# A change to a kernel

A Trainium2 kernel in raw Bass. Each change is traced through the code before it is run; then its result is given, and at the end why.

## The inputs

From the reference program:

~~~python
D_MODEL = 1024
BATCH = 1
SEQ = 512
DEPTH = 1
GRID_W = 64
CTX_LEN = 256
N_MIXERS = 4
EPS = 1e-6
N_MOD = 6
FNET_GROUPS = 4
FNET_GROUP_DIM = D_MODEL // FNET_GROUPS
NA_HEADS = 16
NA_HEAD_DIM = D_MODEL // NA_HEADS
NA_WIN_ROWS = 8
NA_WIN_COLS = 16
SG_CHUNK = 128
SG_GROUPS = 4
SG_DIM = D_MODEL
SG_GROUP_DIM = SG_DIM // SG_GROUPS
ATT_HEADS = 16
ATT_KV_HEADS = 4
ATT_GROUP = ATT_HEADS // ATT_KV_HEADS
ATT_HEAD_DIM = D_MODEL // ATT_HEADS
ATT_Q_BLOCK = 128
ROPE_THETA = 10000.0
FFN_DIM = 2816
FFN_CONV = 3
CONV_WIDTH = D_MODEL
CONV_K = 3
RET_HEADS = 4
RET_QK_DIM = D_MODEL // RET_HEADS
RET_V_DIM = 2 * RET_QK_DIM
RET_QK = RET_HEADS * RET_QK_DIM
RET_V = RET_HEADS * RET_V_DIM
CHUNK = 128
ROPE_BASE = 10000.0
D_FF = -(-8 * D_MODEL // (3 * 256)) * 256
IN_SIZES = (CONV_WIDTH, CONV_WIDTH, CONV_WIDTH, RET_QK, RET_QK, RET_V, RET_V, D_MODEL, D_MODEL)
N_IN = sum(IN_SIZES)
_drawn_inputs = setup_inputs
def setup_inputs(seed=0):
    out = dict(first_inputs(seed))
    for name, value in second_inputs(seed + 1).items():
        if name != "x":
            out[name + "_2"] = value
    return out
def setup_inputs(seed=0):
    import zlib
    import numpy as np
    out = dict(_drawn_inputs(seed))
    spreads = {}
    factors = {'b_mod': 3.503,
     'g_norm_mix': 8.0,
     'g_norm_ffn': 6.199,
     'b_ffn_conv': 21.598,
     'g_ret_2': 3.775}
    for name, (base, spread) in spreads.items():
        noise = np.random.default_rng([zlib.crc32(name.encode()), seed]).standard_normal(out[name].shape)
        drawn = base * np.exp(spread * noise) if base else spread * noise
        out[name] = jnp.asarray(drawn.astype(out[name].dtype))
    for name, factor in factors.items():
        out[name] = (out[name] * factor).astype(out[name].dtype)
    return out
~~~

## The kernel

This version passes the check below. Parts that the changes do not touch are left out, as marked.

~~~python
from contextlib import ExitStack
import numpy as np
import concourse.bass as bass
from concourse import mybir
P = 128
D = 1024
T = 512
KT = D // P
TT = T // P
FF = 2816
FT = FF // P
GROUP = 256
HEADS, QK, V = 4, 256, 512
QT, VT = QK // P, V // P
EPS = 1e-6
PANEL = 8 * P
RAW, SPLIT = 4, 2
MOD_STEPS = 2
# ... lines 19 to 24 stand in the diff
PAIR = 2
OUT_POOL = 5
OUT_STORES = ((0, 2), (5, 6), (2, 5), (6, 8))
QUAD = 4
DOWN = FT // 2
REL = T + (TT - 1) * P
EIGHT = 6
SEVENS = FT - EIGHT
UP = 0
DN = [UP + PAIR * EIGHT, 0]
MIX = DN[0] + 2 * DOWN
EIGHT_GATES = 6
EIGHT_MIX = 6 + EIGHT_GATES
HEAD0 = MIX + EIGHT_MIX
KEPT = HEADS - 1
HEAD1 = HEAD0 + 2 * QT + VT + KT
HEADP = 2 * QT + VT + VT
HEAD3 = HEAD1 + (KEPT - 1) * HEADP
ROUT = HEAD3 + HEADP + VT
WO = ROUT + VT
DN[1] = WO + KT
SEVEN = [UP + PAIR * EIGHT, WO + KT, HEAD0]
START = [EIGHT, 0, 0, 0, 0]
STORES = KEPT * VT // PAIR
MIXES = (5 * KT - EIGHT_MIX) // PAIR + STORES
BASE = [0, SEVENS + MIXES, SEVENS, None, SEVENS + MIXES + FT]
LOADS = [16 * PAIR * n // RAW for n in (SEVENS, SEVENS + MIXES, SEVENS + MIXES + FT)]
MIX_PAIRS = []
for i in range(KT // 2 - 1):
    MIX_PAIRS += [("first", 2 + 2 * i), ("second", 2 + 2 * i), ("value", 2 + 2 * i), ("kept", i)]
MIX_PAIRS += [("gate", 6), ("kept", 3), ("gate", 8), ("kept", 4), ("gate", 10), ("kept", 5), ("gate", 12), ("gate", 14)]
NORMED = (3, 5, 6)
HALF = T // 2
HALVES = [slice(i * HALF, (i + 1) * HALF) for i in range(2)]
FNET_FULL = 4
FNET_TILES = [(m, slice(0, T)) for m in range(FNET_FULL)] + [(m, t_) for t_ in HALVES for m in range(FNET_FULL, KT)]
FNET_HALF = KT - FNET_FULL
FNET_RING = 6
FNET_BANKS = [2 + n % FNET_RING for n in range(len(FNET_TILES))]
FNET_LOADS = 16 * KT // RAW
FIRST = 2 * PAIR
S_FIRST = FT - 2 * PAIR
XC, GB, GC, WQ, WK, WV, GSW, GA, GR = np.cumsum([0, D, D, D, D, D, 2 * D, 2 * D, D]).tolist()
VECTORS = [("c", KT), ("b_mod", 6 * KT), ("g_norm_mix", KT),
           ("g_norm_ffn", KT), ("g_final", KT),
           ("w_ffn_conv", 3 * FT), ("b_ffn_conv", FT), ("g_mix_2", KT), ("w_conv_2", 3 * KT),
           ("g_ret_2", HEADS * VT), ("g_ffn_2", KT), ("g_final_2", KT)]
AT, _n = {}, 0
for _name, _count in VECTORS:
    AT[_name] = _n
    _n += _count
# ... lines 76 to 129 left out
def earlier(p, by=1):
# ... lines 131 to 149 left out
def tables():
# ... lines 151 to 160 left out
    made = {"identity": np.eye(P), "dft_tokens": dft_tokens, "dft_features": dft_features, "rope": rope, "relative": relative}
    return {n: np.ascontiguousarray(v.astype(np.float32)) for n, v in made.items()}
def build(nc, t, out):
# ... lines 164 to 168 left out
    with ctx:
        def sb(name, shape, dt=F32):
# ... lines 171 to 199 left out
        ones = sb("ones", [P, P])
        eps_ones = sb("eps_ones", [P, P])
        ps = ctx.enter_context(nc.psum_tensor("ps", [P, 8, T], F32))
# ... lines 203 to 216 left out
        identity = tmp[:, 0, 0:P]
# ... lines 218 to 364 left out
        consts_set = sem("consts_set")
        chain, act_chain = sem("chain"), sem("act_chain")
        silu_c_made, silu_row_made, silu_row_copied = sem("silu_c_made"), sem("silu_row_made"), sem("silu_row_copied")
# ... lines 368 to 396 left out
        gate_done, gate_scaled, gate_free = sem("gate_done"), sem("gate_scaled"), sem("gate_free")
        decay_args, decay_made = sem("decay_args"), sem("decay_made")
        qk_done, rot_step, rot_made, rot_hi_made, rot_ready = (
            sem(n) for n in ("qk_done", "rot_step", "rot_made", "rot_hi_made", "rot_ready"))
        v_done, v_summed, v_mean, v_hi_made, v_ready = (sem(n) for n in ("v_done", "v_summed", "v_mean", "v_hi_made", "v_ready"))
        s_done, s_decayed, s_hi_made, s_ready = (sem(n) for n in ("s_done", "s_decayed", "s_hi_made", "s_ready"))
        mid_done, mid_free, mid_added = sem("mid_done"), sem("mid_free"), sem("mid_added")
        o_done, o_squared, o_added, o_summed, o_std, o_rstd = (
            sem(n) for n in ("o_done", "o_squared", "o_added", "o_summed", "o_std", "o_rstd"))
        gsw_done, gsw_scaled, gsw_silu, o_gated, ret_made, ret_hi_made, ret_ready = (
            sem(n) for n in ("gsw_done", "gsw_scaled", "gsw_silu", "o_gated", "ret_made", "ret_hi_made", "ret_ready"))
        merge_hi_made, merge_ready = sem("merge_hi_made"), sem("merge_ready")
        wo_done, wo_free = sem("wo_done"), sem("wo_free")
        out_gained, out_made, out_made_pool = (
            [sem(f"{n}{i}") for i in range(2)] for n in ("out_gained", "out_made", "out_made_pool"))
        out_stored = sem("out_stored")
        block = ctx.enter_context(nc.Block())
        @block.sync
        def _(sp):
            def view(w, k):
                return w.rearrange("(k p) n -> p k n", k=k)
            w_up = view(t["w_ffn_up"], KT)
            w_in = view(t["w_in_2"], KT)
            w_out_r = t["w_r_out_2"].rearrange("(h k p) n -> p h k n", h=HEADS, k=VT)
            def panel(p, slot, src, blocks):
                if isinstance(p, int) and HEAD0 <= p < HEAD0 + RAW:
                    pair_free(pair_of(2, MIXES - 2 + (p - HEAD0) // PAIR), (p - HEAD0) % PAIR)
                else:
                    sp.wait_ge(split_done, p - RAW + 1)
                dst = raw[:, slot, :].rearrange("p (k n) -> p k n", k=blocks)
                sp.dma_start(dst, src).then_inc(raw_loaded[slot], 16)
            w_mod = t["w_mod_t"].rearrange("(c m p) k -> p c m k", c=6, m=KT)
            def shift_chunk(slots):
                for i in slots:
                    m = MOD_STEPS * i
                    sp.dma_start(mod_early[:, m:m + MOD_STEPS, :], w_mod[:, 0, m:m + MOD_STEPS, :]).then_inc(mod_early_loaded[i], 16)
            def mod_chunk(c, slots=range(MOD_SLOTS)):
                for i in slots:
                    m = MOD_STEPS * i
                    if c != 1:
                        sp.wait_ge(mod_step, mod_done(MOD_ORDER[MOD_ORDER.index(c) - 1], m + MOD_STEPS - 1))
                    sp.dma_start(modw[:, m:m + MOD_STEPS, :], w_mod[:, c, m:m + MOD_STEPS, :]).then_inc(modw_loaded[i], 16)
            def fnet_panel(m):
                slot = fnet_slot(m)
                sp.dma_start(raw[:, slot, :], t["w_fnet_panels"][m]).then_inc(raw_loaded[slot], 16)
            def dft_table(n):
                sp.dma_start(raw[:, n, :].rearrange("p (k n) -> p k n", k=2), view(t["dft_tokens"], TT)[:, 2 * n:2 * n + 2, :]
                             ).then_inc(dft_loaded[n], 16)
            def x_tile(a):
                sp.dma_start(x_tok[:, a, :], t["x"][a * P:(a + 1) * P, :]).then_inc(x_loaded[a], 16)
# ... lines 447 to 453 stand in the diff
            x_tile(3)
            mod_chunk(1, [0, 1])
            sp.dma_start(raw[:, 2, :].rearrange("p (k n) -> p k n", k=2), view(t["dft_features"], 2)).then_inc(dftd_loaded, 16)
            mod_chunk(1, [2, 3])
            shift_chunk([0, 1])
            fnet_panel(0)
            shift_chunk([2, 3])
            sp.wait_ge(dft_split, 2)
            fnet_panel(1)
            sp.wait_ge(dft_split, 4)
            fnet_panel(2)
            mod_chunk(2)
            sp.dma_start(cols[:, :], t["columns"][:, EARLY:]).then_inc(cols_loaded, 16)
            sp.dma_start(dec, t["decays"]).then_inc(cols_loaded, 16)
            sp.wait_ge(xr_made, TT)
            sp.wait_ge(xr_hi_made, TT)
            sp.dma_start(res[:, :, :], view(t["x_t"], KT)).then_inc(xt_loaded, 16)
            sp.wait_ge(fnet_split, 1)
            fnet_panel(4)
            sp.wait_ge(dft_split, TT + 1)
            sp.wait_ge(dc_step, DC_DONE)
            fnet_panel(3)
            mod_chunk(4, [0])
            sp.wait_ge(fnet_split, 2)
            fnet_panel(5)
            mod_chunk(4, [1])
            sp.wait_ge(fnet_split, 3)
            fnet_panel(6)
            mod_chunk(4, [2])
            sp.wait_ge(fnet_split, 4)
            fnet_panel(7)
            mod_chunk(4, [3])
            def up_panels(j, u):
                base = UP + PAIR * j
                slot = (UP + PAIR * u) % RAW
                g, v = w_up[:, :, ds(j * P, P)], w_up[:, :, ds(j * P + FF, P)]
                panel(base, slot, g, KT)
                panel(base + 1, (slot + 1) % RAW, v, KT)
            def first_panel(p):
                sp.wait_ge(fnet_split, 5 if p == 3 else p + 6)
                sp.dma_start(raw[:, p, :], t["w_up_first"][p]).then_inc(raw_loaded[p], 16)
            mod_chunk(3, [0, 1])
            first_panel(0)
            mod_chunk(3, [2])
            first_panel(1)
            mod_chunk(3, [3])
            first_panel(2)
            first_panel(3)
            def down_source(w_down, q, k):
                return view(w_down, FT)[:, 2 * k:2 * k + 2, q * QUAD * P:(q + 1) * QUAD * P]
# ... lines 504 to 577 left out
                                     ).then_inc(raw_loaded[slot], 16)
            mix_panels()
            def rel_table(h):
                if not isinstance(h, int) or h:
                    sp.wait_ge(s_decayed, h * TT)
                sp.dma_start(decay[:, :], t["relative"]).then_inc(rel_loaded, 16)
            def head_projections(h, base, b0):
                for u in range(2 * QT):
                    src = w_in[:, :, ds(h * QK + (WQ, WK)[u // QT] + (u % QT) * P, P)]
                    panel(base + u, (b0 + u) % RAW, src, KT)
                for u in range(VT):
                    src = w_in[:, 2 * u:2 * u + 2, ds(h * V + WV, V)]
                    panel(base + 2 * QT + u, (b0 + u) % RAW, src, 2)
            def head_gate(h, base, b0):
                for u in range(VT):
                    panel(base + u, (b0 + u) % RAW, w_in[:, :, ds(h * V + GSW + u * P, P)], KT)
            def ret_out(h, base, b0):
                for u in range(VT):
                    if isinstance(h, int):
                        src = w_out_r[:, h, :, 2 * u * P:2 * (u + 1) * P]
                    else:
                        src = w_out_r[:, ds(h, 1), :, 2 * u * P:2 * (u + 1) * P].rearrange("p h k n -> p (h k) n")
                    panel(base + u, (b0 + u) % RAW, src, VT)
            rel_table(0)
            head_projections(0, HEAD0, HEAD0)
            w_a = view(t["w_a_out_2"], KT)
            for m in range(KT):
                p = HEAD0 + 2 * QT + VT + m
                panel(p, p % RAW, w_a[:, :, m * P:(m + 1) * P], KT)
            with sp.Fori(1, KEPT) as h:
                base = h * HEADP + (HEAD1 - HEADP)
                rel_table(h)
                head_projections(h, base, HEAD1)
                ret_out(h - 1, base + 2 * QT + VT, HEAD1)
            rel_table(KEPT)
            head_projections(KEPT, HEAD3, HEAD3)
            ret_out(KEPT - 1, HEAD3 + 2 * QT + VT, HEAD3)
            head_gate(KEPT, HEAD3 + HEADP, HEAD3)
            ret_out(HEADS - 1, ROUT, ROUT)
            w_o = view(t["w_o_2"], KT)
            for m in range(KT):
                panel(WO + m, (WO + m) % RAW, w_o[:, :, m * P:(m + 1) * P], KT)
            seven_panels(1)
            down_units(1, "w_ff_down_2")
            sp.wait_ge(s_decayed, HEADS * TT)
            sp.dma_start(identity_late, t["identity"]).then_inc(rel_loaded, 16)
            for i in range(2):
                t_ = slice(i * HALF, (i + 1) * HALF)
                for m0, m1 in OUT_STORES:
                    if m0 < OUT_POOL:
                        sp.wait_ge(out_made[i], m1)
# ... lines 629 to 635 stand in the diff
            nc.gpsimd.memset(zero[:, :], 0.0).then_inc(consts_set, 1)
            nc.gpsimd.memset(eps[:, :], EPS).then_inc(consts_set, 1)
# ... lines 638 to 643 stand in the diff
            def fnet_lo(m):
                hi, lo = fnet_weights(m)
                pool.wait_ge(fnet_hi_made, m + 1)
                nc.gpsimd.tensor_tensor(lo, raw[:, fnet_slot(m), :], f32(hi), SUB).then_inc(fnet_split, 1)
            pool.wait_ge(dftd_hi_made, 1)
            nc.gpsimd.tensor_tensor(flat(wide_lo, S_DFTD), raw[:, 2, :], f32(flat(wide_hi, S_DFTD)), SUB).then_inc(dft_split, 1)
            pool.wait_ge(silu_row_copied, 1)
            for m in range(SHIFT_POOL):
                pool.wait_ge(mod_early_loaded[m // MOD_STEPS], 16)
                nc.gpsimd.tensor_tensor(mod_early[:, m, :], mod_early[:, m, :], rope_flat, MUL).then_inc(shift_product, 1)
            fnet_lo(0)
            for m in range(KT):
                pool.wait_ge(f_hi_made, m + 1)
                pool.wait_ge(mod_step, mod_done(0, SHIFT_POOL + m // 2))
                nc.gpsimd.tensor_tensor(act_lo[:, m, 1:], f_tile(m)[:, 1:], f32(act_hi[:, m, 1:]), SUB).then_inc(f_ready, 1)
            def first_split(p):
                hi, lo = first_weights(p)
                pool.wait_ge(hi_made, p + 1)
                nc.gpsimd.tensor_tensor(lo, raw[:, p, :], f32(hi), SUB).then_inc(split_done, 1)
            def fnet_add(n):
                t_ = FNET_TILES[n][1]
                pool.wait_ge(res_squared[0], n + 1)
                pool.wait_ge(squares_added[0], n - 1)
                nc.gpsimd.tensor_tensor(tmp[:, 0, t_], tmp[:, 0, t_], tmp[:, 1, t_], ADD).then_inc(squares_added[0], 1)
            for m in range(1, 6):
                fnet_lo(m)
            fnet_add(1)
            fnet_lo(6)
            fnet_lo(7)
            fnet_add(2)
            first_split(0)
            fnet_add(3)
            first_split(1)
            fnet_add(4)
            first_split(2)
            fnet_add(5)
            fnet_add(6)
            first_split(3)
            def split(p, slot, two, loads, used):
                pool.wait_ge(raw_loaded[slot], loads)
                pool.wait_ge(panel_used, used)
                nc.gpsimd.tensor_tensor(w_hi[:, two, 0:1], raw[:, slot, 0:1], zero[:, :], ADD)
                nc.gpsimd.tensor_scalar(w_hi[:, two, 1:], raw[:, slot, 1:], 1.0, 0.0, MUL, ADD).then_inc(hi_made, 1)
                pool.wait_ge(hi_made, p + 1)
                nc.gpsimd.tensor_tensor(w_lo[:, two, :], raw[:, slot, :], f32(w_hi[:, two, :]), SUB).then_inc(split_done, 1)
            for p in range(FIRST, SEVEN[0] - 2):
                split(p, p % RAW, p % SPLIT, FNET_LOADS + 16 + p // RAW * 16, p - FIRST + 1 if p < FIRST + SPLIT else p - SPLIT + 1)
            def add5(p):
                v = raw_pair(p)[1]
                raw_pair_loaded(pool, p, 1)
# ... lines 694 to 795 left out
                forms(2, 3)
                forms(3)
                pool.wait_ge(product_done, counted(PRODUCTS, unit[3], F6))
                std_split(f, 8, 0)
                add5(unit[4])
                std_split(f, 8, 1)
                add7(unit[4])
                forms(4, 5)
                forms(5)
                pool.wait_ge(product_done, counted(PRODUCTS, unit[5], F6))
                std_split(f, 11, 0)
                std_split(f, 11, 1)
            pool_periods(1, FT)
            pool_down(1)
            for i in range(2):
                t_ = slice(i * HALF, (i + 1) * HALF)
                for m in range(OUT_POOL, KT):
                    pool.wait_ge(out_gained[i], m - OUT_POOL + 1)
                    pool.wait_ge(norm_std[3], 2 * i + 2)
                    nc.gpsimd.tensor_tensor(gates[:, m, t_], gates[:, m, t_], tmp[:, 2, t_], MUL).then_inc(out_made_pool[i], 1)
        @block.tensor
        def _(pe):
            mm = nc.tensor.matmul
            def product(o, w, wl, a, al, start, stop, opens=False):
                ins = mm(o, w, a, start=start, stop=False)
                if opens:
                    ins.then_inc(panel_used, 1)
                mm(o, wl, a, start=False, stop=False)
                return mm(o, w, al, start=False, stop=stop)
            def w_block(two, b, n=P):
                hi, lo = two if isinstance(two, tuple) else (w_hi[:, two, :], w_lo[:, two, :])
                return hi[:, b * n:(b + 1) * n], lo[:, b * n:(b + 1) * n]
            def tile(o, p, two, a_hi, a_lo, ready=None, k=KT, part=0, parts=1, again=False, between=None):
                if part == 0 and p is not None:
                    pe.wait_ge(split_done, p + 1)
                opens = p is not None and not (isinstance(p, int) and p == 0) and part == 0 and not again
                for b in range(k):
                    if ready:
                        pe.wait_ge(ready[0], ready[1] + b + 1)
                    ins = product(o, *w_block(two, parts * b + part), a_hi[:, b, :], a_lo[:, b, :], b == 0, b == k - 1,
                                  opens=opens and b == 0)
                    if between and b == between[0]:
                        between[1]()
                return ins
            def dft_tokens(tiles):
                for k in range(TT):
                    if tiles[0] == 0:
                        pe.wait_ge(xr_made, k + 1)
                        pe.wait_ge(dft_split, k + 1)
                    for m in tiles:
                        ins = product(u_bank(m), xr_hi[:, k, m * P:(m + 1) * P], xr_lo[:, k, m * P:(m + 1) * P],
# ... lines 847 to 859 stand in the diff
            for m in (6, 7):
                pe.wait_ge(u_copied, m - 5)
                dft_tokens([m])
            half = T // 2
            def features(o, m, part, c0, n):
                g, e = m // 2, m % 2
                sl = slice(part * GROUP + e * P, part * GROUP + (e + 1) * P)
                for k in range(2):
                    ins = product(o[:, 0:n], wide_hi[:, S_DFTD + k, sl], wide_lo[:, S_DFTD + k, sl],
                                  wide_hi[:, S_U + 2 * g + k, c0:c0 + n], wide_lo[:, S_U + 2 * g + k, c0:c0 + n],
                                  k == 0, k == 1)
                return ins
            pe.wait_ge(dft_split, TT + 1)
            for m in range(3):
                pe.wait_ge(u_made, 2 * m + 4)
                features(f_odd(m), m, 1, half, half)
            for m in range(3):
                features(f_even(m), m, 0, 0, half + 2).then_inc(f_done, 1)
            for m in range(3, KT):
                pe.wait_ge(f_made, 3 * (m - 2))
                features(f_even(m), m, 0, 0, half + 2)
                features(f_odd(m), m, 1, half, half).then_inc(f_done, 1)
            pe.wait_ge(f_made, 3 * (KT - 2))
            pe.wait_ge(dc_step, DC_SUMMED)
            for m in range(KT):
                g, e = m // 2, m % 2
                for k in range(2):
                    c0 = k * 2 * GROUP + e * P
                    ins = mm(dc_psum[:, m:m + 1], raw[:, 2, c0:c0 + P], udc[:, 2 * g + k:2 * g + k + 1], start=k == 0, stop=k == 1)
            ins.then_inc(dc_step, 1)
            halves = HALVES
            def half_sums(i, bank):
                n = FNET_FULL + FNET_HALF * (i + 1)
                pe.wait_ge(squares_added[0], FNET_FULL - 1 + (FNET_HALF - 1) * (i + 1))
                pe.wait_ge(res_squared[0], n)
                mm(ps[:, bank, halves[i]], ones[:, :], tmp[:, 0, halves[i]], start=True, stop=False)
                mm(ps[:, bank, halves[i]], ones[:, :], tmp[:, 1, halves[i]], start=False, stop=True).then_inc(norm_summed[0], 1)
            for n, (m, t_) in enumerate(FNET_TILES):
                if n >= FNET_RING:
                    pe.wait_ge(fnet_free, n - FNET_RING + 1)
                pe.wait_ge(fnet_split, m + 1)
                if n == 0:
                    t_ = halves[1]
                    tile(ps[:, FNET_BANKS[n], t_], None, fnet_weights(m), act_hi[:, :, t_], act_lo[:, :, t_], (f_ready, 0))
                    pe.wait_ge(dc_step, DC_READY)
                    t_ = halves[0]
                tile(ps[:, FNET_BANKS[n], t_], None, fnet_weights(m), act_hi[:, :, t_], act_lo[:, :, t_]).then_inc(fnet_done, 1)
                if n == len(FNET_TILES) - 3:
                    half_sums(0, 3)
            def norm(n, banks, tokens=slice(0, T)):
                pe.wait_ge(squares_added[n], KT - 1)
                if len(banks) == 2:
                    mm(ps[:, banks[1], tokens], ones[:, :], tmp[:, 1, tokens], start=True, stop=False)
                    mm(ps[:, banks[1], tokens], eps_ones[:, :], tmp[:, 0, tokens], start=False, stop=True)
                mm(ps[:, banks[0], tokens], ones[:, :], tmp[:, 0, tokens], start=True, stop=True).then_inc(norm_summed[n], 1)
# ... lines 915 to 1043 left out
            def token_sums(i, slots):
                for s, squares, stop in slots:
                    pe.wait_ge(res_squared[3], squares)
                    for b in range(2):
                        c0 = i * HALF + b * P
                        ins = mm(token_sum(i, b), tmp[:, s, c0:c0 + P], ones[:, 0:1], start=s == 0, stop=stop)
                return ins
            def spread(i):
                for o in ((ps[:, 2, 0:HALF], ps[:, 0, HALF:T]), (ps[:, 1, HALF:T], ps[:, 3, 0:HALF]))[i]:
                    for b in range(2):
                        pe.wait_ge(norm_rstd[3], 3 * i + 2 + b)
                        ins = mm(o[:, b * P:(b + 1) * P], ones[:, :], diagonals[i][b], start=True, stop=True)
# ... lines 1056 to 1180 left out
            for a in range(TT):
                ins = mm(ps[:, 7, a:a + 1], tmp[:, 4, a * P:(a + 1) * P], ones[:, 0:1], start=True, stop=True)
            ins.then_inc(keys_done, 1)
            def out_sum(h):
                pe.wait_ge(o_added, h * (VT - 1) + VT - 1)
                mm(ps[:, 2, :], ones[:, :], tmp[:, 5, :], start=True, stop=True).then_inc(o_summed, 1)
            def head_projections(h, base):
                first_head = isinstance(h, int) and h == 0
                for u in range(2 * QT):
# ... lines 1190 to 1200 left out
                    tile(ps[:, u, :], base + u, u % 2, act_hi, act_lo).then_inc(qk_done, 1)
# ... lines 1202 to 1205 left out
                for u in range(VT):
                    p = base + 2 * QT + u
# ... lines 1208 to 1234 left out
            def head_gate(h, base):
                pe.wait_ge(mid_free, h * KT + KT)
                for e in range(VT):
                    if e >= 2:
                        pe.wait_ge(gsw_scaled, e - 1)
                    tile(ps[:, e % 2, :], base + e, e % 2, act_hi, act_lo).then_inc(gsw_done, 1)
                    if e == 0:
                        out_sum(h)
            def ret_out(h, base, last=False):
                ret_hi, ret_lo = (w[:, S_RET:S_RET + VT, :] for w in (wide_hi, wide_lo))
                if last:
                    pe.wait_ge(gsw_scaled, VT - 1)
                    pe.wait_ge(o_std, HEADS)
                    for m, k in [(m, k) for ks in (range(VT - 1), [VT - 1]) for m in range(2) for k in ks]:
                        if k == 0 and m % 2 == 0:
                            pe.wait_ge(split_done, base + m // 2 + 1)
# ... lines 1251 to 1253 left out
                        ins = product(ps[:, m, :], *w_block((base + m // 2) % 2, 2 * k + m % 2), ret_hi[:, k, :], ret_lo[:, k, :],
# ... lines 1255 to 1257 left out
                for m in range(2 if last else 0, KT):
# ... lines 1259 to 1263 left out
                        pe.wait_ge(s_decayed, h * TT + TT + m + 1)
                    tile(ps[:, m % 4, :], base + m // 2, (m // 2) % 2, ret_hi, ret_lo, (ret_ready, h * VT) if m == 0 else None,
                         k=VT, part=m % 2, parts=2).then_inc(mid_done, 1)
            head_projections(0, HEAD0)
            scores(0)
            for m in range(KT):
                if m < 4:
                    pe.wait_ge(s_decayed, m + 1)
                else:
                    pe.wait_ge(mid_free, m - 3)
                tile(ps[:, m % 4, :], HEAD0 + 2 * QT + VT + m, m % 2, wide_hi[:, S_CONV:S_CONV + KT, :],
                     wide_lo[:, S_CONV:S_CONV + KT, :], (mix_ready, 0) if m == 0 else None).then_inc(mid_done, 1)
            attend(0)
            def later_head(h, base):
                head_projections(h, base)
                scores(h)
                ret_out(h - 1, base + 2 * QT + VT)
                attend(h)
            with pe.Fori(1, KEPT) as h:
                later_head(h, h * HEADP + (HEAD1 - HEADP))
            later_head(KEPT, HEAD3)
            head_gate(KEPT, HEAD3 + HEADP)
            ret_out(HEADS - 1, ROUT, last=True)
            for m in range(KT):
                if m >= 4:
                    pe.wait_ge(act_ready[2], m - 3)
                tile(ps[:, 4 + m % 4, :], WO + m, m % 2, wide_hi[:, S_MERGE:S_MERGE + KT, :], wide_lo[:, S_MERGE:S_MERGE + KT, :],
                     (merge_ready, 0) if m == 0 else None).then_inc(wo_done, 1)
            seven_up(1)
            down_strassen(1)
            down_end()
        @block.scalar
        def _(act):
            do = nc.scalar.activation
            def hi_of(dst, src, made, **how):
                do(dst, src, ACT.Identity, **how).then_inc(made, 1)
            act.wait_ge(early_loaded, 16)
            do(silu_c, early_cols("c", 0, KT), ACT.Silu).then_inc(silu_c_made, 1)
            act.wait_ge(consts_set, 5)
            do(small[:, 6, 0:1], eps[:, :], ACT.Sqrt)
            def x_squares(a):
                act.wait_ge(x_loaded[a], 16)
                if a:
                    act.wait_ge(act_chain, a)
                do(tmp[:, 5:7, :].rearrange("p s t -> p (s t)"), x_tok[:, a, :], ACT.Square,
                   accum_out=small[:, 0, a:a + 1]).then_inc(act_chain, 1)
                act.wait_ge(act_chain, a + 1)
                do(small[:, 1, a:a + 1], small[:, 0, a:a + 1], ACT.Sqrt, scale=1.0 / D, bias=eps[:, :]).then_inc(x_std, 1)
            def x_hi(a):
                act.wait_ge(x_rstd, a + 1)
                hi_of(xr_hi[:, a, :], x_tok[:, a, :], xr_hi_made, scale=small[:, 2, a:a + 1])
# ... lines 1315 to 1326 stand in the diff
            for m in range(2):
                act.wait_ge(u_done, m + 1)
                do(u_tile(m), u_bank(m), ACT.Identity).then_inc(u_copied, 1)
            def fnet_hi(m):
                slot = fnet_slot(m)
                act.wait_ge(raw_loaded[slot], 16 * (m // RAW + 1))
                hi_of(fnet_weights(m)[0], raw[:, slot, :], fnet_hi_made)
            def u_hi(m):
                if m < 2:
                    act.wait_ge(u_copied, m + 1)
                act.wait_ge(u_done, m + 1)
                act.wait_ge(mod_step, mod_done(1, m))
                hi_of(wide_hi[:, S_U + m, :], u_tile(m), u_hi_made, scale=gain_mix[:, m:m + 1])
            def shift_sum(m):
                act.wait_ge(shift_product, m + 1)
                do(mod_early[:, m, :], mod_early[:, m, :], ACT.Identity, scale=float(T), bias=early_cols("b_mod", m, 1),
                   accum_out=shift_dc[:, m:m + 1]).then_inc(shift_summed, 1)
            for m in range(KT):
                u_hi(m)
                if m == 5:
                    shift_sum(0)
                if m == 6:
                    fnet_hi(0)
            shift_sum(1)
            shift_sum(2)
            def f_hi(m):
                act.wait_ge(f_made, 3 * (m + 1))
                act.wait_ge(shift_summed, m // 2 + 1)
                hi_of(act_hi[:, m, 1:], f_tile(m)[:, 1:], f_hi_made)
                if m == 0:
                    shift_sum(3)
            for m in range(KT):
                act.wait_ge(f_done, m + 1)
                if m >= 2:
                    act.wait_ge(f_made, 3 * (m - 1))
                do(f_sine(m), f_odd(m)[:, 0:T // 2], ACT.Identity).then_inc(f_q_copied, 1)
                if m:
                    f_hi(m - 1)
            f_hi(KT - 1)
            fnet_hi(1)
            act.wait_ge(dc_step, DC_DONE)
            do(dc_column(act_hi), dc_psum, ACT.Identity).then_inc(dc_step, 1)
            for m in range(2, 5):
                fnet_hi(m)
            act.wait_ge(cols_loaded, 32)
            do(lgt[:, 0, :], dec, ACT.Abs).then_inc(act_chain, 1)
            act.wait_ge(act_chain, TT + 1)
            do(lgt[:, 1, :], lgt[:, 0, :], ACT.Exp, scale=-1.0).then_inc(lg_exp, 1)
            def load_sqrt():
                do(small[:, 6, 0:1], eps[:, :], ACT.Sqrt)
            halves = HALVES
# ... lines 1378 to 1609 left out
            for sl, kept in silu_kept:
                do(kept, rope_flat[:, sl], ACT.Identity).then_inc(silu_row_copied, 1)
            ffn_gate()
            act.wait_ge(silu_row_copied, 3)
            act.wait_ge(wide_ready[0], FT)
            for sl, kept in silu_kept:
                do(silu_psum[:, sl], kept, ACT.Identity).then_inc(silu_row_copied, 1)
# ... lines 1617 to 1877 left out
        @block.vector
        def _(dve):
            tt, ts, stt = nc.vector.tensor_tensor, nc.vector.tensor_scalar, nc.vector.scalar_tensor_tensor
            links = [0]
            def link(ins):
                links[0] += 1
                ins.then_inc(chain, 1)
                dve.wait_ge(chain, links[0])
            def lo_of(dst, src, hi, made, ready, n):
                dve.wait_ge(made, n)
                tt(dst, src, f32(hi), SUB).then_inc(ready, 1)
            def x_rstds(a):
                dve.wait_ge(x_std, a + 1)
                nc.vector.reciprocal(small[:, 2, a:a + 1], small[:, 1, a:a + 1]).then_inc(x_rstd, 1)
            def x_lo(a):
                dve.wait_ge(x_rstd, a + 1)
                dve.wait_ge(xr_hi_made, a + 1)
                stt(out=xr_lo[:, a, :], in0=x_tok[:, a, :], scalar=small[:, 2, a:a + 1], in1=f32(xr_hi[:, a, :]),
                    op0=MUL, op1=SUB).then_inc(xr_made, 1)
            def dft_lo(k):
                dve.wait_ge(dft_hi_made, k + 1)
                hi, lo = (w[:, S_DFT + k, :] for w in (wide_hi, wide_lo))
                tt(lo, dft_rows(k), f32(hi), SUB).then_inc(dft_split, 1)
            def mod_bias(c):
                return early_cols("b_mod", c * KT, KT)
            def mod_tile(c, m):
                if c == 0:
                    w, dst, scale = mod_early[:, m, :], shift_dc, float(T)
                    dve.wait_ge(mod_early_loaded[m // MOD_STEPS], 16)
                else:
                    w = modw[:, m, :]
                    dst, scale = {1: (gain_mix, early_cols("g_norm_mix", m, 1)), 4: (gain_ffn, early_cols("g_norm_ffn", m, 1))
                                  }.get(c, (mod[:, c * KT:(c + 1) * KT], 1.0))
                    dve.wait_ge(modw_loaded[m // MOD_STEPS], 16 * (MOD_ORDER.index(c) + 1))
                nc.vector.tensor_tensor_reduce(out=w, in0=w, in1=silu_psum, scale=scale,
                                               scalar=mod_bias(c)[:, m:m + 1], op0=MUL, op1=ADD, accum_out=dst[:, m:m + 1]
                                               ).then_inc(mod_step, 1)
            def mod_tiles(c, tiles=range(KT)):
                for m in tiles:
                    mod_tile(c, m)
            def u_lo(m):
                dve.wait_ge(u_hi_made, m + 1)
                dve.wait_ge(mod_step, mod_done(1, m))
                stt(out=wide_lo[:, S_U + m, :], in0=u_tile(m), scalar=gain_mix[:, m:m + 1],
                    in1=f32(wide_hi[:, S_U + m, :]), op0=MUL, op1=SUB).then_inc(u_made, 1)
            dve.wait_ge(early_loaded, 16)
            link(stt(out=mod_bias(1), in0=mod_bias(1), scalar=1.0, in1=early_cols("g_norm_mix", 0, KT), op0=ADD, op1=MUL))
            link(stt(out=mod_bias(4), in0=mod_bias(4), scalar=1.0, in1=early_cols("g_norm_ffn", 0, KT), op0=ADD, op1=MUL))
            link(ts(mod_bias(0)[:, 0:SHIFT_POOL], mod_bias(0)[:, 0:SHIFT_POOL], float(T) / D, None, MUL))
            link(ts(mod_bias(0)[:, SHIFT_POOL:KT], mod_bias(0)[:, SHIFT_POOL:KT], float(T), None, MUL))
# ... lines 1928 to 1945 stand in the diff
            u_lo(2)
            u_lo(3)
# ... lines 1948 to 1958 stand in the diff
                dve.wait_ge(mod_step, mod_done(0, KT - 1))
                hi, lo = (f32(dc_column(w[:, S_U:S_U + KT, :])) for w in (wide_hi, wide_lo))
                for m in range(KT):
                    ins = ts(udc[:, m:m + 1], lo[:, m:m + 1], hi[:, m:m + 1], shift_dc[:, m:m + 1], ADD, ADD)
                ins.then_inc(dc_step, 1)
            half = T // 2
            for m in range(KT):
                even, odd, f = f_even(m), f_sine(m), f_tile(m)
                if m >= 3:
                    dve.wait_ge(f_ready, m - 2)
                dve.wait_ge(f_q_copied, m + 1)
# ... lines 1970 to 1977 stand in the diff
            dve.wait_ge(dc_step, DC_HI_MADE)
            tt(dc_column(act_lo), dc_psum, f32(dc_column(act_hi)), SUB).then_inc(dc_step, 1)
            halves = HALVES
            def add_squares(n, m, both=False):
                if m:
                    s = 1 if not both else 2 if m % 2 else 5
                    dve.wait_ge(res_squared[n], m + 1)
                    if both:
                        tt(tmp[:, 1, :], tmp[:, 1, :], tmp[:, s + 1, :], ADD)
                    tt(tmp[:, 0, :], tmp[:, 0, :], tmp[:, s, :], ADD).then_inc(squares_added[n], 1)
                    dve.wait_ge(squares_added[n], m)
            def gained_lo(n, m, gain):
                dve.wait_ge(norm_hi_made[n], m + 1)
                stt(out=act_lo[:, m, :], in0=res[:, m, :], scalar=gain, in1=f32(act_hi[:, m, :]), op0=MUL, op1=SUB
                    ).then_inc(act_ready[n], 1)
            def rstd(n, std, count=1, tokens=slice(0, T)):
                dve.wait_ge(norm_std[n], count)
                nc.vector.reciprocal(std[:, tokens], std[:, tokens]).then_inc(norm_rstd[n], 1)
                dve.wait_ge(norm_rstd[n], count)
            def fnet_residual(n):
                m, t_ = FNET_TILES[n]
                dve.wait_ge(fnet_done, n + 1)
                stt(out=res[:, m, t_], in0=ps[:, FNET_BANKS[n], t_], scalar=mod[:, 2 * KT + m:2 * KT + m + 1],
                    in1=res[:, m, t_], op0=MUL, op1=ADD).then_inc(fnet_free, 1)
            def fnet_add(n):
                t_ = FNET_TILES[n][1]
                i = (n - FNET_FULL) // FNET_HALF if n >= FNET_FULL else 0
                dve.wait_ge(res_squared[0], n + 1)
                tt(tmp[:, 0, t_], tmp[:, 0, t_], tmp[:, 1, t_], ADD).then_inc(squares_added[0], 1)
                dve.wait_ge(squares_added[0], n - i)
            mod_tiles(2, range(2, KT))
            dve.wait_ge(mod_step, mod_done(2, KT - 1))
            dve.wait_ge(xt_loaded, 16)
            dve.wait_ge(f_ready, KT)
            mod_tiles(4, range(0, 2))
            fnet_residual(0)
            mod_tiles(4, range(2, 4))
            fnet_residual(1)
            mod_tiles(4, range(4, 7))
            fnet_residual(2)
            mod_tiles(4, range(7, 8))
            mod_tiles(3, range(0, 2))
            fnet_residual(3)
            mod_tiles(3, range(2, 4))
            fnet_residual(4)
            mod_tiles(3, range(4, 6))
            fnet_residual(5)
            mod_tiles(3, range(6, 8))
            fnet_residual(6)
            fnet_residual(7)
# ... lines 2028 to 2206 left out
            def ffn_product():
# ... lines 2208 to 2261 left out
                dve.wait_ge(silu_row_copied, 5)
                mod_tiles(5)
# ... lines 2264 to 2745 left out
~~~

## The check

Each version is built for the chip and then run in the instruction-level simulator with its race detector on. The run must end, and the outputs must be finite and agree with the reference within bounds. A version can fail by a data race, a semaphore race, a deadlock, NaN or inf, wrong values, a read of memory that it has not written, or a refusal by the build. The simulator fills memory that was never written with NaN and refuses most reads of bytes that still belong to an earlier tile.

## Change 1, to the kernel above

~~~diff
--- before.py
+++ after.py
@@ -19,6 +19,7 @@
 MOD_SLOTS = KT // MOD_STEPS
 MOD_ORDER = (1, 2, 4, 3, 5)
 SHIFT_POOL = 4
+WARM = 7
 U_BANKS = 6
 F_BANK = (4, 6, 2)
 DC_SUMMED, DC_DONE, DC_HI_MADE, DC_READY = 1, 2, 3, 4
@@ -447,7 +448,6 @@
             sp.dma_start(early[:, 0:EARLY], t["columns"][:, 0:EARLY]).then_inc(early_loaded, 16)
             x_tile(0)
             dft_table(0)
-            sp.dma_start(identity, t["identity"]).then_inc(out_stored, 16)
             x_tile(1)
             dft_table(1)
             x_tile(2)
@@ -629,7 +629,7 @@
                     else:
                         sp.wait_ge(out_made_pool[i], m1 - OUT_POOL)
                     sp.dma_start(out[m0 * P:m1 * P, t_].rearrange("(k p) n -> p k n", p=P), gates[:, m0:m1, t_]).then_inc(out_stored, 16)
-            sp.wait_ge(out_stored, 16 + 16 * 2 * len(OUT_STORES))
+            sp.wait_ge(out_stored, 16 * 2 * len(OUT_STORES))
         @block.gpsimd
         def _(pool):
             nc.gpsimd.memset(ones[:, :], 1.0).then_inc(consts_set, 1)
@@ -638,6 +638,8 @@
             nc.gpsimd.memset(eps_squared[:, :], EPS * EPS).then_inc(consts_set, 1)
             nc.gpsimd.memset(eps_ones[:, :], EPS).then_inc(consts_set, 1)
             pool.wait_ge(consts_set, 5)
+            nc.gpsimd.affine_select(identity, ones[:, :], pattern=[[-1, P]], compare_op=ALU.is_equal, fill=0.0, base=0,
+                                    channel_multiplier=1).then_inc(consts_set, 1)
             for k in range(TT):
                 pool.wait_ge(dft_loaded[k // 2], 16)
                 nc.gpsimd.tensor_scalar(wide_hi[:, S_DFT + k, :], dft_rows(k), 1.0, 0.0, MUL, ADD).then_inc(dft_hi_made, 1)
@@ -847,13 +849,14 @@
                                       wide_hi[:, S_DFT + k, :], wide_lo[:, S_DFT + k, :], k == 0, k == TT - 1)
                         if k == TT - 1:
                             ins.then_inc(u_done, 1)
-            pe.wait_ge(consts_set, 5)
+            pe.wait_ge(consts_set, 6)
             pe.wait_ge(early_loaded, 16)
-            pe.wait_ge(out_stored, 16)
             pe.wait_ge(silu_c_made, 1)
             for k in range(KT):
                 ins = mm(silu_psum[:, k * P:(k + 1) * P], silu_c[:, k:k + 1].broadcast_to([P, P]), identity, start=True, stop=True)
             ins.then_inc(silu_row_made, 1)
+            for k in range(WARM):
+                mm(ps[:, 7, 0:P], ones[:, :], identity, start=True, stop=True)
             dft_tokens(range(4))
             dft_tokens([4])
             dft_tokens([5])
@@ -1315,12 +1318,12 @@
             x_squares(0)
             x_hi(0)
             x_squares(1)
+            x_hi(1)
             x_squares(2)
-            x_hi(1)
+            x_hi(2)
             act.wait_ge(silu_row_made, 1)
             do(rope_flat, silu_psum, ACT.Identity).then_inc(silu_row_copied, 1)
             x_squares(3)
-            x_hi(2)
             x_hi(3)
             act.wait_ge(dftd_loaded, 16)
             hi_of(flat(wide_hi, S_DFTD), raw[:, 2, :], dftd_hi_made)
@@ -1928,18 +1931,19 @@
             x_rstds(0)
             dft_lo(0)
             x_lo(0)
+            dft_lo(1)
             x_rstds(1)
-            dft_lo(1)
+            x_lo(1)
             dft_lo(2)
             x_rstds(2)
-            x_lo(1)
             dft_lo(3)
+            x_lo(2)
+            dve.wait_ge(silu_row_made, 1)
+            mod_tiles(1, [0])
             x_rstds(3)
-            dve.wait_ge(silu_row_copied, 1)
-            mod_tiles(1, [0])
-            x_lo(2)
+            mod_tiles(1, [1])
             x_lo(3)
-            mod_tiles(1, range(1, 4))
+            mod_tiles(1, range(2, 4))
             u_lo(0)
             u_lo(1)
             mod_tiles(1, range(4, 6))
@@ -1948,11 +1952,9 @@
             mod_tiles(1, range(6, 8))
             u_lo(4)
             u_lo(5)
-            mod_tile(0, 4)
             u_lo(6)
-            mod_tile(0, 5)
             u_lo(7)
-            mod_tile(0, 6)
+            mod_tiles(0, range(4, 6))
             def shift_columns():
                 dve.wait_ge(u_made, KT)
                 dve.wait_ge(shift_summed, SHIFT_POOL)
@@ -1970,8 +1972,8 @@
                 tt(f[:, 1:half], even[:, 1:half], odd[:, 1:half], SUB).then_inc(f_made, 1)
                 tt(f[:, T - 1:half:-1], even[:, 1:half], odd[:, 1:half], ADD).then_inc(f_made, 1)
                 nc.vector.tensor_copy(f[:, half:half + 1], even[:, half:half + 1]).then_inc(f_made, 1)
-                if m == 0:
-                    mod_tile(0, 7)
+                if m < 2:
+                    mod_tile(0, 6 + m)
                 if m == 3:
                     shift_columns()
             mod_tiles(2, range(2))
~~~

### Trace

1. The hunks in order.
- a: constant `WARM = 7`.
- b: SP loses the DMA of `identity` (`tmp[:, 0, 0:P]`) and its +16 on `out_stored`.
- c: SP's last wait on `out_stored` goes from 144 to 128.
- d: Pool gains `affine_select` from `ones` into `identity`, +1 on `consts_set`.
- e: PE waits `consts_set` 6, drops the `out_stored` wait, gains 7 matmuls into `ps[:, 7, 0:P]`.
- f: ACT moves `x_hi(1)` and `x_hi(2)` earlier; the copy `silu_psum` to `rope_flat` now follows `x_hi(2)`.
- g: DVE reorders `x_rstds`, `x_lo`, `dft_lo`, `mod_tiles(1, ..)`; its wait changes from `silu_row_copied` 1 to `silu_row_made` 1.
- h: `mod_tile(0, 4)` and `(0, 5)` move after `u_lo(7)`; `(0, 6)` leaves this place.
- i: `mod_tile(0, 6)` and `(0, 7)` run in trips m = 0, 1 of the f loop.

2. Hunks b and c, `out_stored`. The remaining increments are 2 halves × 4 stores × 16 = 128, equal to `16 * 2 * len(OUT_STORES)`. PE's wait on it leaves with the DMA. The count agrees.

3. Hunk d. Five memsets (`ones`, `zero`, `eps`, `eps_squared`, `eps_ones`) give `consts_set` 5. `pool.wait_ge(consts_set, 5)` stands before the read of `ones`, so the Q7 cores see finished data. Both operands are in SBUF, legal for Pool.
- The index is base + partition − column, zero on the diagonal. There `is_equal` keeps 1.0, elsewhere the fill is 0.0: all 128 × 128 elements are written, as an identity. The Trainium skill does not say how `affine_select` is encoded.
- Can different increments meet a wait? The sixth is issued only after 5 is reached, so `act.wait_ge(consts_set, 5)` means the five memsets and PE's 6 means the select. No ambiguity.
- The next Pool instruction writes `wide_hi[:, S_DFT + k, :]`, other bytes.

4. Hunk e, the warm matmuls. They read `ones` and `identity` behind `consts_set` 6, as single groups with `start=True, stop=True`, 128 fp32 columns within one bank. Question: does bank 7 hold `silu_psum`, 1024 columns or two banks, which ACT and DVE read from `silu_row_made` on? `U_BANKS = 6` and `F_BANK = (4, 6, 2)` bear on it, but the definitions of `silu_psum`, `u_bank`, `f_even` and `f_odd` are left out. Bank 7 stays open on the printed lines.
- Pool's `fnet_add`, a later writer of `tmp[:, 0]`, waits on `res_squared[0]`. In the printed part this stage follows `fnet_done`, which PE raises after the warm matmuls, as matmuls complete in program order. The ACT lines that raise `res_squared[0]` are left out.

5. Hunks f and g, deadlock. ACT: `x_squares(0)` gives `x_std` 1; DVE `x_rstds(0)`; ACT `x_hi(0)`; DVE `x_lo(0)`. `x_hi(1)` needs `x_rstd` 2; before `x_rstds(1)` DVE needs `dft_hi_made` 2, from Pool, and `x_std` 2 from `x_squares(1)`, which precedes `x_hi(1)`. Trip 2 is alike: `x_squares(2)`, `x_rstds(2)`, `x_hi(2)`, `x_lo(2)`. Last trip: the ACT copy needs `silu_row_made`, from PE matmuls that wait only on `consts_set`, `early_loaded`, `silu_c_made`. `x_squares(3)` then feeds `x_rstds(3)`, `x_hi(3)`, `x_lo(3)`. No cycle, and `dft_split`, `xr_made`, `x_rstd` still count in index order.

6. Hunk g, the changed wait. Two engines read `silu_psum`.
- ACT: `act.wait_ge(silu_row_made, 1)`, then `do(rope_flat, silu_psum, ACT.Identity).then_inc(silu_row_copied, 1)`.
- DVE: `mod_tile(1, 0)` runs `tensor_tensor_reduce(out=w, in0=w, in1=silu_psum, ...)` over the whole row.
- `silu_psum` is a matmul output, hence PSUM, whichever banks it has.
- Before: `dve.wait_ge(silu_row_copied, 1)` put DVE's read after ACT's copy completed. Now both wait on `silu_row_made` 1.

7. Is there another edge from the copy to `mod_tile(1, 0)`? DVE's waits up to it: `x_std` 3, `xr_hi_made` 3, `dft_hi_made` 4, `silu_row_made` 1, `modw_loaded[0]` 16. `x_std` 3 comes from `x_squares(2)` and `xr_hi_made` 3 from `x_hi(2)`; both stand before the copy in ACT's stream. `modw_loaded[0]` comes from `mod_chunk(1, [0, 1])`, where `c != 1` is false and no wait is issued. `x_std` 4, the first ACT increment after the copy, is awaited in `x_rstds(3)`, one line too late.

8. The reverse edge, from `mod_tile(1, 0)` to the copy. ACT's waits before the copy are `x_rstd` 3 and `silu_row_made` 1; its first wait on `mod_step` is in `u_hi(0)`, later. `x_rstd` 3 is raised before `mod_tile(1, 0)`. Neither direction is ordered.
- The timing does not rule out overlap: `x_hi(2)` ends, ACT begins the 1024-column copy, DVE runs `x_lo(2)` of similar length and then reads the same banks.
- The Trainium skill, PSUM — Partial Sum Buffer, states that two engines on one bank and quadrant at once raise `PSUM_COLLISION`, a ScalarE read against a VectorE read included, and that colliding readers mostly get wrong data. Both reads span 128 partitions and every column. This is an unordered pair of PSUM bank accesses.

9. `mod_tile(1, 1)` follows `x_rstds(3)`, which waits `x_std` 4. That increment belongs to an ACT instruction queued behind the copy on a strict FIFO queue, with an `act_chain` wait between. The later reads therefore have an edge that `mod_tile(1, 0)` lacks.

10. Hunks h and i, `mod_step`. Old order: chunk 1 tiles 0..7, then chunk 0 tiles 4, 5, 6, 7. The new order is the same, so `mod_done` keeps its values and each tile still runs once.
- Pool, trip m, waits `mod_done(0, SHIFT_POOL + m // 2)`: m = 0, 1 need tile 4; m = 2, 3 tile 5; m = 4, 5 tile 6; m = 6, 7 tile 7.
- DVE trip m ≥ 3 waits `f_ready` m − 2: trip 3 needs Pool trip 0, trip 7 needs Pool trip 4. Tile 6 runs in DVE trip 0 and tile 7 in trip 1, long before. No cycle.
- `shift_columns` at m = 3 waits `mod_done(0, KT - 1)`, raised in trip 1.
- `mod_early[:, m]` is written by tile m before Pool passes the matching wait; `f_tile` is defined in lines left out.
- `u_lo(6)` and `u_lo(7)` wait on `u_hi_made` and chunk 1 steps only, all earlier in the streams.

11. Weighing. The counts on `out_stored`, `consts_set` and `mod_step` agree, and no cycle appears. The new identity is written whole and awaited. Bank 7 cannot be settled from the printed lines, and would be a race too if shared. The printed fault is that of steps 6 to 8: ACT's copy and DVE's `mod_tile(1, 0)` read the banks of `silu_psum` with no ordering either way, after DVE's wait on `silu_row_copied` was replaced and `x_rstds(3)` moved behind `mod_tile(1, 0)`. A pass would need the detector to let a read against a read go by. The forecast is a PSUM bank conflict reported as a data race, early in the run.

Verdict before the run: it fails with a data race (chance of passing: 22 in 100).

### Result

The version failed with a data race.

~~~text
PsumBankConflict: PSUM bank conflict (core 0): DVE READ(ps) and the earlier Activation READ(ps) both use PSUM bank 0, partitions 0-31, and nothing orders them: the earlier instruction is Activation instruction #12 and engine DVE is only synchronized with Activation instructions through #11.
Prior Instruction I-8947 : ACT Activation wait:S[silu_row_made]>=1 out=[dt.float32@rope_set:[[1024, 128], [1, 1024]]] in=[dt.float32@ps_set:[[4096, 128], [1, 1024]], 0, 1, 0] func=ActivationFunctionType.Identity  update:S[silu_row_copied]++1
Current Instruction I-11061 : DVE TENSOR_TENSOR_REDUCE wait:S[modw_loaded0]>=16 out=[dt.float32@gates_set:[[8192, 128], [1, 1024]], dt.float32@tmp_set+2136:[[3584, 128], [1, 1]]] in=[dt.float32@gates_set:[[8192, 128], [1, 1024]], dt.float32@ps_set:[[4096, 128], [1, 1024]], dt.float32@tmp_set+2064:[[3584, 128], [1, 1]], dt.float32@tmp_set+2104:[[3584, 128], [1, 1]]] isa_opcode=174 verify=True op_name=TENSOR_TENSOR_REDUCE rd1_en=True subdim=0 shape=CustomDveShape.TTSS imm2=0.0 row=1 perf_max=0 stateful=False 
~~~

## Trying a fix

Steps 6 to 8 found it: Activation #12 is the `silu_psum` copy, the DVE `TENSOR_TENSOR_REDUCE` is `mod_tile(1, 0)`, and the clash is in bank 0. DVE reaches only #11, so its wait can count the copy's own increment, `silu_row_copied` 1.

~~~diff
--- before.py
+++ after.py
@@ -1939,5 +1939,5 @@
             dft_lo(3)
             x_lo(2)
-            dve.wait_ge(silu_row_made, 1)
+            dve.wait_ge(silu_row_copied, 1)
             mod_tiles(1, [0])
             x_rstds(3)
~~~

The wait places every DVE read of `silu_psum` after ACT's copy. It adds no cycle: before the copy ACT needs only `x_rstd` 3 and `silu_row_made` 1, and DVE raises `x_rstd` 3 earlier. The message puts `silu_psum` in banks 0 and 1, clear of the warm matmuls' bank 7. What remains is a second fault behind left-out bank and tile definitions, or in the new select. A pass is likely. Chance of passing: 87 in 100.

The patched version passed the check.

The pass confirms that waiting on `silu_row_copied` clears the conflict; the patched version was not run on a chip. It cures the fault with the one needed edge, giving up the early start of `mod_tile(1, 0)` but keeping the other hunks. The forecast's "needs only `x_rstd` 3 and `silu_row_made` 1" is false: ACT also waits on `early_loaded`, `consts_set`, `x_loaded` and `act_chain`. Of all the semaphores that ACT awaits before the copy, DVE raises just `x_rstd`, so no cycle follows.

## Why change 1 failed

The deciding rule comes from the message and from the Trainium skill, PSUM — Partial Sum Buffer: two engines must be kept apart on one bank and quadrant, reads against reads included. Before the change, `dve.wait_ge(silu_row_copied, 1)` gave that order. A chip would be harmed when the reads overlap: the same page reports `PSUM_COLLISION`, status 1004 and mostly wrong data for colliding readers.

The trace in hindsight. Steps 6 to 8 decided it, and their finding of no edge in either direction holds. Three of their details are false. Step 7's list of DVE's waits leaves out `early_loaded`, `chain` and DVE's own `x_rstd`. Step 8's list of ACT's waits leaves out `early_loaded`, `consts_set`, `x_loaded` and `act_chain`. None of these gives an edge between the copy and `mod_tile(1, 0)`. Step 7 also calls `x_std` 4 the first ACT increment after the copy, but the `act_chain` increment of `x_squares(3)` comes before it; `x_std` 4 is the first that DVE awaits. Step 4 rested on left-out definitions, and the result settles its doubt: `silu_psum` spans banks 0 and 1, so the warm matmuls in bank 7 do not share it. The patched version keeps them, as it keeps `affine_select`, and passes the check. Step 10 leaned on the unprinted `mod_done` and `f_tile`. The doubt of step 11, whether a read against a read is reported, is settled: it is.

To carry over. When a wait before a PSUM read is moved from another reader's completion semaphore to the producer's, list every engine that reads or writes that bank in the same quadrants and check that each two accesses by different engines are ordered, directly or through a chain of waits. Two reads of one bank and quadrant by ACT and DVE need ordering as much as a write and a read do.
